# A change to a kernel

A Trainium2 kernel in raw Bass. Each change is traced through the code before it is run; then its result is given, and at the end why.

## The inputs

From the reference program:

~~~python
D_MODEL = 1024
BATCH = 1
SEQ = 128
DEPTH = 1
DEC_BATCH = 1
DEC_SEQ = 512
PAST_LEN = 256
GRID_W = 64
N_HEADS = 8
HEAD_DIM = 64
V_HEAD_DIM = 2 * HEAD_DIM
Q_WIDTH = N_HEADS * 2 * HEAD_DIM
ATTN_WIDTH = N_HEADS * V_HEAD_DIM
ROPE_AXIS_DIM = HEAD_DIM // 2
ROPE_BASE = 10000.0
Q_BLOCK = 128
CHUNK = 128
GMLP_WIDTH = D_MODEL
N_GMLP_GROUPS = 8
GMLP_GROUP_DIM = GMLP_WIDTH // N_GMLP_GROUPS
N_EXPERTS = 16
EC_CAPACITY_FACTOR = 2
D_EXPERT = 2048
IN_WIDTH = 2 * Q_WIDTH + ATTN_WIDTH + 2 * GMLP_WIDTH + 2 * D_MODEL
EPS = 1e-6
kernel_name = "hybrid_diffattn_gmlp_ecmoe_prefix_step"
_drawn_inputs = setup_inputs
def setup_inputs(seed: int = 0) -> dict:
    key = jax.random.key(seed)
    ks = jax.random.split(key, 32)
    f32 = jnp.float32
    nrm = lambda k, shape, s: jax.random.normal(k, shape, f32) * s
    D = D_MODEL
    return {
        'x_prompt': nrm(ks[0], (BATCH, SEQ, D), 1.0),
        'x_sample': nrm(ks[1], (DEC_BATCH, DEC_SEQ, D), 1.0),
        'cache_k': nrm(ks[2], (DEC_BATCH, DEPTH, PAST_LEN, N_HEADS, 2, HEAD_DIM), 1.0),
        'cache_v': nrm(ks[3], (DEC_BATCH, DEPTH, PAST_LEN, N_HEADS, V_HEAD_DIM), 1.0),
        'c': nrm(ks[4], (DEC_BATCH, D), 1.0),
        'c_ctx': nrm(ks[5], (D,), 1.0),
        'w_ada': nrm(ks[6], (DEPTH, D, 6 * D), D ** -0.5),
        'b_ada': nrm(ks[7], (DEPTH, 6 * D), 0.02),
        'norm1_g': 1.0 + nrm(ks[8], (DEPTH, D), 0.02),
        'norm2_g': 1.0 + nrm(ks[9], (DEPTH, D), 0.02),
        'w_in': nrm(ks[10], (DEPTH, D, IN_WIDTH), D ** -0.5),
        'q_norm_g': 1.0 + nrm(ks[11], (DEPTH, HEAD_DIM), 0.02),
        'k_norm_g': 1.0 + nrm(ks[12], (DEPTH, HEAD_DIM), 0.02),
        'lambda_q1': nrm(ks[13], (DEPTH, HEAD_DIM), 0.1),
        'lambda_k1': nrm(ks[14], (DEPTH, HEAD_DIM), 0.1),
        'lambda_q2': nrm(ks[15], (DEPTH, HEAD_DIM), 0.1),
        'lambda_k2': nrm(ks[16], (DEPTH, HEAD_DIM), 0.1),
        'subln_g': 1.0 + nrm(ks[17], (DEPTH, V_HEAD_DIM), 0.02),
        'gmlp_ln_g': 1.0 + nrm(ks[18], (DEPTH, GMLP_WIDTH), 0.02),
        'gmlp_ln_b': nrm(ks[19], (DEPTH, GMLP_WIDTH), 0.02),
        'w_spatial': nrm(ks[20], (DEPTH, N_GMLP_GROUPS, CHUNK, CHUNK), CHUNK ** -0.5),
        'b_spatial': 1.0 + nrm(ks[21], (DEPTH, N_GMLP_GROUPS, CHUNK), 0.02),
        'w_out': nrm(ks[22], (DEPTH, D, D), D ** -0.5),
        'w_router': nrm(ks[23], (DEPTH, D, N_EXPERTS), D ** -0.5),
        'w_gate_e': nrm(ks[24], (DEPTH, N_EXPERTS, D, D_EXPERT), D ** -0.5),
        'w_up_e': nrm(ks[25], (DEPTH, N_EXPERTS, D, D_EXPERT), D ** -0.5),
        'w_down_e': nrm(ks[26], (DEPTH, N_EXPERTS, D_EXPERT, D), D_EXPERT ** -0.5),
    }
def setup_inputs(seed=0):
    import zlib
    import numpy as np
    out = dict(_drawn_inputs(seed))
    spreads = {}
    factors = {'norm1_g': 3.367,
     'norm2_g': 2.952,
     'q_norm_g': 8.0,
     'k_norm_g': 3.112,
     'lambda_q1': 4.781,
     'lambda_k1': 5.044,
     'lambda_q2': 4.768,
     'lambda_k2': 4.994,
     'subln_g': 3.882,
     'gmlp_ln_g': 5.567,
     'gmlp_ln_b': 5.296,
     'b_spatial': 4.607}
    for name, (base, spread) in spreads.items():
        noise = np.random.default_rng([zlib.crc32(name.encode()), seed]).standard_normal(out[name].shape)
        drawn = base * np.exp(spread * noise) if base else spread * noise
        out[name] = __import__('jax').numpy.asarray(drawn.astype(out[name].dtype))
    for name, factor in factors.items():
        out[name] = (out[name] * factor).astype(out[name].dtype)
    return out
~~~

## The kernel

This version passes the check below. Parts that the changes do not touch are left out, as marked.

~~~python
from contextlib import ExitStack
import numpy as np
import concourse.bass as bass
from concourse import mybir
F32 = mybir.dt.float32
F32R = mybir.dt.float32r
U32 = mybir.dt.uint32
ALU = mybir.AluOpType
ACT = mybir.ActivationFunctionType
AX = mybir.AxisListType
P = 128
D = 1024
KT = D // P
LAT = 512
CTX = 128
NL = LAT // P
NT = NL + CTX // P
# ... lines 18 to 23 left out
G = 8
E = 16
FE = 2048
CAP_L = 2 * LAT // E
# ... lines 28 to 32 left out
CW = 512
CK = 4
# ... lines 35 to 60 left out
    before = [m for m in range(n) if RAW_SLOT[m] == RAW_SLOT[n]]
# ... lines 62 to 74 left out
    before = [m for m in SPLIT[:SPLIT_AT[n]] if split_slot(m) == split_slot(n)]
# ... lines 76 to 87 left out
NROWS = 40 + 6 * KT
# ... lines 89 to 117 left out
def unit_groups(u):
    h, t = u // NT, u % NT
    own = groups_a(u - 2) if u >= 2 else []
# ... lines 121 to 143 left out
STRIP = 32
COLS_X = CAP_L + STRIP
PARTS_X = COLS_X // STRIP
QUARTER = D // 4
# ... lines 148 to 153 stand in the diff
PLACE = {t: p for p, t in enumerate(ORDER)}
def second_halves():
    first = ORDER[0]
    steps = [("C", 0), ("N", first, 0), ("W", first, 1), ("X", first, 0), ("X", ORDER[1], 0), ("N", first, 1), ("R", first)]
    for p in range(1, NL):
        t, before = ORDER[p], ORDER[p - 1]
        steps += [("X", before, 1), ("S", before), ("N", t, 0), ("W", t, 1), ("L", before), ("N", t, 1)]
        if p < NL - 1:
            steps += [("P", before), ("R", t), ("X", ORDER[p + 1], 0)]
# ... lines 163 to 177 stand in the diff
GROUP = [range(NL), range(NL, NT)]
# ... lines 179 to 187 stand in the diff
    before = [p for m, p in enumerate(P2[:n]) if bank2(m) == bank2(n)]
    return before[-1] if before else None
def emptier(p):
    return "act" if p[0] == "X" else "context" if p[0] == "W" and p[1] == NL else "dve"
# ... lines 192 to 194 left out
def constants():
    half = HD // 4
# ... lines 197 to 202 left out
    sin = np.zeros((TOK, HD), np.float32)
    cos[:LAT] = np.cos(ang)
    sin[:LAT] = np.sin(ang) * sign
    rope = np.stack([a.reshape(NT, P, HD).transpose(1, 0, 2) for a in (cos, sin)], axis=1)
    ident = np.eye(P, dtype=np.float32)
    hilo = np.zeros((P, 2), np.float32)
    for strip in range(4):
        hilo[32 * strip:32 * strip + 2] = np.eye(2, dtype=np.float32)
# ... lines 211 to 217 stand in the diff
        return nc.dram_tensor(name, shape, F32, kind="Internal").ap()
    q_d, k_d, v_d = (scratch(n, [TOK, D]) for n in ("q_scr", "k_scr", "v_scr"))
    xn_d = [scratch("xn_scr_l", [LAT, D]), scratch("xn_scr_c", [CTX, D])]
    gate_d = scratch("gate_scr", [2, 2, D])
    w_ada = A["w_ada"].rearrange("z k n -> (z k) n")
    w_in = A["w_in"].rearrange("z k n -> (z k) n")
    w_out = A["w_out"].rearrange("z k n -> (z k) n")
    w_gate = A["w_gate_e"].rearrange("z e (k p) n -> (z e) p k n", p=P)
# ... lines 226 to 249 left out
    def expert_buffer(i):
        return raw_slot(EXPERT_SLOT[i % NEX]).rearrange("p a n -> p (a n)")
# ... lines 252 to 254 left out
    def place(name, shape, dt=F32, offset=None):
        size = 4 * int(np.prod(shape[1:]))
        o = at[0] if offset is None else offset
        assert o + size <= end, (name, o + size - end)
        if offset is None:
            at[0] += (size + 31) // 32 * 32
        return nc.alloc_sbuf_tensor_at(name, list(shape), dt, offset=o)
# ... lines 262 to 269 left out
    ident = place("ident_sb", [P, P])
# ... lines 271 to 275 left out
    root = place("root", [P, 40])
    rstd = place("rstd", [P, 40])
    newton = place("newton", [P, 40])
# ... lines 279 to 285 stand in the diff
    wspT = place("wspT", [P, G, P])
    bstat = place("bstat", [P, NT, 2, 6])
    mv = place("mv", [P, NT, 2])
# ... lines 289 to 295 left out
    WORK = at[0]
# ... lines 297 to 302 left out
    rows = place("rows", [NROWS, P], offset=WORK + 4 * NT * D + 4096)
# ... lines 304 to 346 left out
    x2 = place("x2", [P, NT, D], offset=WORK)
# ... lines 348 to 358 left out
    older = place("older", [P, E])
# ... lines 360 to 362 left out
    gate_l = place("gate_l", [2 * E, 2 * CAP_L])
    idx_ul = place("idx_ul", [2 * E, CAP_L], U32)
    idx_fl = place("idx_fl", [2 * E, 2 * CAP_L])
    gate_r = place("gate_r", [2 * E, 2 * CAP_L])
    idx_rl = place("idx_rl", [2 * E, 2 * CAP_L])
    gate_x = place("gate_x", [E, CAP_C])
    gate_sx = place("gate_sx", [E, 4, STRIP])
    idx_ux = place("idx_ux", [E, CAP_C], U32)
# ... lines 371 to 376 stand in the diff
    amp_x = place("amp_x", [P, KT, COLS_X])
    shift_x = place("shift_x", [P, KT, COLS_X])
    gate2_l = place("gate2_l", [P, CW])
# ... lines 380 to 382 left out
    xm = place("xm", [P, KT, COLS_X])
    assert at[0] <= LOW
    at[0] = KEEP
    xe = place("xe", [P, KT, COLS_X])
    hT = place("hT", [P, 3, FE // P, STRIP])
    sg = place("sg", [P, 3, CW])
# ... lines 389 to 394 stand in the diff
    assert at[0] <= WORK - 512
    xg = place("xg", [P, PARTS_X, QUARTER], offset=WORK)
    xt = place("xt", [P, PARTS_X, KT, STRIP], offset=WORK + 4 * COLS_X * KT)
# ... lines 398 to 400 left out
    bank_all = nc.alloc_psum_tensor("banks", [P, 8, CW], F32)
    def bank(i):
        return bank_all[:, i, :]
    with ctx:
        def sem(name):
            return ctx.enter_context(nc.semaphore(name))
        def sems(names):
            return [sem(n) for n in names.split()]
        raw_in = [sem(f"raw_in{i}") for i in range(NRAWE + NOWN)]
        hi_done, lo_done, chunk_read = sems("hi_done lo_done chunk_read")
        dve_self, pool_self = sems("dve_self pool_self")
        rows_in, const_in, lam_in, wsp_in, ln_in, wr_in = sems("rows_in const_in lam_in wsp_in ln_in wr_in")
        x_load = [sem(f"x_load{t}") for t in range(NT)]
        rowsT_done, cols_ready, cond_ready, lam_sums, lam_exps = sems("rowsT_done cols_ready cond_ready lam_sums lam_exps")
        var_ready, log_ready, root_done = sems("var_ready log_ready root_done")
        ssum_ready, xn_ready, amp_ready, h_hi_ready, h_ready, k_hi, k_lo = sems("ssum_ready xn_ready amp_ready h_hi_ready h_ready k_hi k_lo")
        ada_done, m4_ready, conv_done, conv_ready = sems("ada_done m4_ready conv_done conv_ready")
        grow_out = [sem(f"grow_out{i}") for i in range(2)]
        piece_done, piece_out_act, piece_out_dve = sems("piece_done piece_out_act piece_out_dve")
        tab_ready, wspT_done, wspT_ready = sems("tab_ready wspT_done wspT_ready")
        sq_free, rstd_ready, swp_ready, qk_ready = sems("sq_free rstd_ready swp_ready qk_ready")
        qk_out = [sem(f"qk_out{i}") for i in range(2)]
        stage_out = [sem(f"stage_out{i}") for i in range(NSTAGE)]
        stage_mul, zn_pre, zn_ready = sems("stage_mul zn_pre zn_ready")
        qk_in, v_in = sem("qk_in"), [sem(f"v_in{i}") for i in range(2)]
        half_done, gate_out, gate_mul = sems("half_done gate_out gate_mul")
        tr_done, qk_hi = sems("tr_done qk_hi")
        tr_emptied = {"qk": sem("qk_lo"), "a": sem("aT_ready")}
        sc_done, max_done, exp_done = ([sem(f"{n}{i}") for i in range(2)] for n in ("sc_done", "max_done", "exp_done"))
        a_done, pv_done, o_ready, osq_ready, og_ready = sems("a_done pv_done o_ready osq_ready og_ready")
        merged, mhi_ready, gate1_in, x2_first, x2_ready, x2_sq, xn2_ready, x2_out = sems("merged mhi_ready gate1_in x2_first x2_ready x2_sq xn2_ready x2_out")
        xn_out = [sem(f"xn_out{i}") for i in range(2)]
        x2_in = [sem(f"x2_in{t}") for t in range(NT)]
        p2_done, p2_emptied, p2_out_act, p2_out_context, rstd2_ready, wrs_ready, ones_ready = sems("p2_done p2_emptied p2_out_act p2_out_context rstd2_ready wrs_ready ones_ready")
        p2_out = {"dve": p2_emptied, "act": p2_out_act, "context": p2_out_context}
# ... lines 436 to 442 stand in the diff
        block = ctx.enter_context(nc.Block(no_gpsimd_drain=True))
        def qk_parts(h, first, ps):
            p = h % 2
# ... lines 446 to 453 left out
        def wait_read(eng, n):
            b = n // 2
            kind, j = BLOCKS[b]
            if kind == "wo":
                eng.wait_ge(p2_done, P2.index(("W", ORDER[-1] if j else NT - 1, j)) + 1)
# ... lines 459 to 465 left out
        def wait_emptied(eng, step):
            who, count = emptied_piece2(P2.index(step))
            eng.wait_ge(p2_out[who], count)
        @block.sync
        def _(sp):
# ... lines 471 to 477 left out
            def load_expert(i):
                slot = EXPERT_SLOT[i]
                sp.dma_start(expert_buffer(i), expert_source(0, i)).then_inc(raw_in[slot], 16)
# ... lines 481 to 485 left out
            for i, name in enumerate(["lambda_q1", "lambda_k1", "lambda_q2", "lambda_k2"]):
                sp.dma_start(lamv[:, i, :], A[name].broadcast_to([P, HD])).then_inc(lam_in, 16)
            sp.dma_start(g_sub[:, :], A["subln_g"].broadcast_to([P, VD])).then_inc(lam_in, 16)
            for i, name in enumerate(["q_norm_g", "k_norm_g"]):
                sp.dma_start(tab[:, i, :, :, :].rearrange("p a t d -> p (a t d)"), A["rope"]).then_inc(lam_in, 16)
                sp.dma_start(gain[:, i, :], A[name].broadcast_to([P, HD])).then_inc(lam_in, 16)
            sp.dma_start(w_sp[:, :, :], A["w_spatial"].rearrange("z g p q -> p (z g) q")).then_inc(wsp_in, 16)
            sp.dma_start(w_r[:, :, :], A["w_router"].rearrange("z (k p) e -> p (z k) e", p=P)).then_inc(wr_in, 16)
# ... lines 494 to 527 left out
            for i in range(2):
                sp.dma_start(gate1[:, i, :], gate_d[i, 0:1, :].broadcast_to([P, D])).then_inc(gate1_in, 16)
            for t in range(NT):
                sp.wait_ge(merged, t + 1)
                sp.dma_start(x2[:, t, :], x_l[:, t, :] if t < NL else x_c[:, 0, :]).then_inc(x2_in[t], 16)
# ... lines 533 to 539 left out
            def store_tile(t):
                p = PLACE[t]
                sp.wait_ge(x2_ready, p + 1)
                sp.dma_start(y_l[:, t, :] if t < NL else y_c[:, 0, :], x2[:, t, :]).then_inc(x2_out if t < NL else x2c_out, 16)
                sp.wait_ge(xn2_ready, p + 1)
                sp.dma_start(xn_d[0][t * P:(t + 1) * P, :] if t < NL else xn_d[1], xn[p % 2][:, :]).then_inc(xn_out[p % 2], 16)
            for t in range(NL):
                store_tile(t)
            sp.wait_ge(p2_done, P2.index(("W", NL, 0)) + 1)
            for i in range(3, 7):
                load_expert(i)
            sp.wait_ge(p2_done, P2.index(("W", NL, 1)) + 1)
# ... lines 552 to 558 stand in the diff
                sp.dma_start(gate2_l[CAP_L * i:CAP_L * i + CAP_L, :], gate_d[0, 1:2, CW * i:CW * i + CW].broadcast_to([CAP_L, CW])).then_inc(gate2_in, 16)
            for i in range(4):
                c = slice(CW // 2 * i, CW // 2 * i + CW // 2)
                sp.dma_start(gate2_c[STRIP * i:STRIP * i + STRIP, :], gate_d[1, 1:2, c].broadcast_to([STRIP, CW // 2])).then_inc(gate2_in, 16)
            def expert_loads(e, last):
                for i in range(EC):
# ... lines 565 to 570 left out
                    sp.wait_ge(chunk_read, e * EC + (i + 1))
                    sp.dma_start(expert_buffer(j % EC), src).then_inc(raw_in[EXPERT_SLOT[j % NEX]], 16)
# ... lines 573 to 577 left out
        def _(act):
# ... lines 579 to 590 left out
            for i, name in enumerate(["c", "c_ctx", "norm1_g", "norm2_g"]):
                v = A[name]
                flat = v.rearrange("(k p) -> k p", p=P) if len(v.shape) == 1 else v.rearrange("z (k p) -> (z k) p", p=P)
                act.dma_start(rows[8 * i:8 * i + 8, :], flat).then_inc(rows_in, 16)
            act.dma_start(rows[32:40, :], A["b_spatial"].rearrange("z g p -> (z g) p")).then_inc(rows_in, 16)
            act.dma_start(rows[40:NROWS, :], A["b_ada"].rearrange("z (k p) -> (z k) p", p=P)).then_inc(rows_in, 16)
            act.dma_start(ident[:, :], A["ident"]).then_inc(rows_in, 16)
            def take_ada(a):
# ... lines 599 to 602 left out
                nc.scalar.activation(m4[:, i % 2, :], bank(ada_bank(a)), ACT.Copy).then_inc(m4_ready, 1)
# ... lines 604 to 618 left out
            def first_hi(k):
                n = 2 * FIRST_K
                act.wait_ge(raw_in[RAW_SLOT[n]], raw_count(n))
                nc.scalar.activation(w_hi[:, split_slot(n), k], raw_slot(RAW_SLOT[n])[:, k], ACT.Copy).then_inc(*((k_hi, 1) if k < CK - 1 else (hi_done, 1)))
# ... lines 623 to 626 left out
            act.dma_start(hilo[:, :], A["hilo"]).then_inc(const_in, 16)
            act.dma_start(pick[:, :, :].rearrange("p a b -> p (a b)"), A["pick"]).then_inc(const_in, 16)
            act.dma_start(b12[:, :], A["b_ada"].rearrange("z (a n) -> (z a) n", n=CW)).then_inc(const_in, 16)
            act.dma_start(quarter[:, :], A["quarter"]).then_inc(quarter_in, 16)
# ... lines 631 to 745 left out
            for u in range(NU):
                own, qk = unit_groups(u)
# ... lines 748 to 836 left out
        def _(dve):
# ... lines 838 to 971 left out
            nc.vector.tensor_reduce(lam[:, 0:2], lamv[:, :, :].rearrange("p (a b) d -> p a b d", b=2)[:, :, 0, :], axis=AX.X,
                                    op=ALU.add).then_inc(lam_sums, 1)
            spatial(0)
            for b in range(FIRST_K, FIRST_B):
# ... lines 976 to 1001 left out
                if (kind, j) == ("v", 1):
# ... lines 1003 to 1005 left out
                    nc.vector.tensor_scalar(var[:, 0:NT], mv[:, :, 1], EPS, None, ALU.add).then_inc(var_ready, 1)
# ... lines 1007 to 1030 left out
                if b == SPATIAL_AFTER:
                    for i in range(2 * NT):
# ... lines 1033 to 1037 left out
                        nc.vector.tensor_tensor(w, bank(n % RING).rearrange("p (g c) -> p g c", c=P), bias, ALU.add).then_inc(piece_out_dve, 1)
                    dve.wait_ge(piece_out_dve, emptied_before(PIECE_AT["sp", 2 * NT - 1] + 1, "dve"))
            link(amplitude(amp2, 3, 24, 0, KT))
            def combine(u):
# ... lines 1042 to 1048 left out
                nc.vector.scalar_tensor_tensor(out=p_0[:, p, 0:nk], in0=p_1[:, p, 0:nk], scalar=rin[:, 1:2], in1=p_0[:, p, 0:nk],
                                               op0=ALU.mult, op1=ALU.add).then_inc(a_done, 1)
            def gated(m):
# ... lines 1052 to 1057 left out
                nc.vector.scalar_tensor_tensor(out=w, in0=gate_s[:, t, :], scalar=1.0, in1=w, op0=ALU.add, op1=ALU.mult).then_inc(gate_mul, 1)
            def router_weights():
# ... lines 1060 to 1063 left out
                nc.vector.tensor_reduce(cpart[:, :, :], w_rc[:, :, :, :].rearrange("p c k e -> p c e k"), axis=AX.X, op=ALU.add).then_inc(wrs_ready, 1)
# ... lines 1065 to 1080 left out
            def heads_ask(first, last):
                c = slice(first * H, last * H)
                dve.wait_ge(osq_ready, NU - NT + last)
                nc.vector.tensor_scalar(var[:, c], var[:, c], 1.0 / VD, EPS, ALU.mult, ALU.add).then_inc(var_ready, 1)
# ... lines 1085 to 1088 left out
            for u in range(NU):
                own, qk = unit_groups(u)
# ... lines 1091 to 1117 left out
            def piece2(step):
                n = P2.index(step)
                dve.wait_ge(p2_done, n + 1)
                return bank(bank2(n))
            def output_half(t, half):
# ... lines 1123 to 1125 left out
                ps = piece2(("W", t, half))
                c = slice(half * CW, (half + 1) * CW)
                s = (t + half) % 2
                own = xw[:, s * CW:s * CW + CW]
# ... lines 1130 to 1154 stand in the diff
                    nc.vector.memset(gate_sx[:, :, :], 0.0)
                    link(nc.vector.memset(idx_sx[:, :, :], 0.0))
                    nc.vector.tensor_copy(cst[:, :, :].rearrange("p c e -> p (c e)"), piece2(("C", t, 0))[:, 0:2 * E]).then_inc(p2_emptied, 1)
                    wait_emptied(dve, ("C", t, 0))
# ... lines 1159 to 1172 left out
                elif what == "T":
                    for half in range(2):
# ... lines 1175 to 1177 left out
                        nc.vector.tensor_tensor(m_lo[:, t, c, :], ps.rearrange("p (k t) -> p k t", k=4), m_hi[:, t, c, :],
                                                ALU.subtract).then_inc(p2_emptied, 1)
                elif what == "W":
                    if t < NL:
                        output_half(t, half[0])
                elif what == "V":
                    output_half(NL, t)
# ... lines 1185 to 1192 stand in the diff
                    part = newton[:, 24 + t:25 + t]
                    if half[0] == 0:
                        link(nc.vector.tensor_scalar(part, newton[:, 8 + t:9 + t], 1.0 / D, EPS, ALU.mult, ALU.add))
                    else:
                        nc.vector.tensor_scalar(var[:, t:t + 1], newton[:, 16 + t:17 + t], 1.0 / D, part, ALU.mult, ALU.add).then_inc(var_ready, 1)
                elif what == "R":
                    finish_rsqrt(1, t, (rstd2_ready, PLACE[t] + 1))
                elif what == "L":
                    g = LG_PLACE[t]
                    nc.vector.scalar_tensor_tensor(out=lg[:, g, :], in0=piece2((what, t, 0))[:, 0:E], scalar=rstd[:, t:t + 1], in1=cst[:, int(t == NL), :],
                                                   op0=ALU.mult, op1=ALU.add).then_inc(p2_emptied, 1)
# ... lines 1204 to 1206 left out
                elif what == "U":
# ... lines 1208 to 1211 left out
                    nc.vector.tensor_tensor(lg[:, g, :], lg[:, g, :], rst[:, g, 3:4].broadcast_to([P, n, E]), ALU.mult).then_inc(aff_ready, 1)
                elif what == "A":
                    ps = piece2((what, t, 0))
                    if t == 0:
                        nc.vector.tensor_copy(affL[0][:, :], ps[0:2 * E, 0:LAT // 2]).then_inc(p2_emptied, 1)
                    else:
                        nc.vector.tensor_copy(affC[0][:, :], ps[0:E, 0:CTX]).then_inc(p2_emptied, 1)
                    wait_emptied(dve, (what, t, 0))
                elif what == "K":
# ... lines 1221 to 1229 left out
                    elif latent:
                        nc.vector.tensor_copy(gate_l[:, CAP_L:], gate_l[:, 0:CAP_L])
                        nc.vector.tensor_copy(twice(gate_r), again(gate_l[:, 0:CAP_L][:, ::-1])).then_inc(top_ready, 1)
# ... lines 1233 to 1235 left out
                    else:
# ... lines 1237 to 1241 left out
                        last.then_inc(idx_ready, 1)
                elif what == "J" and t == 0:
# ... lines 1244 to 1247 left out
                    nc.vector.tensor_scalar(others[:, :], chosen[:, :], -1.0, 1.0, ALU.mult, ALU.add)
                    nc.vector.tensor_tensor(gate_l2[:, :], gate_a, older[:, :], ALU.max).then_inc(p2_emptied, 1)
                    wait_emptied(dve, (what, t, 0))
                elif what == "J":
                    ps = piece2((what, t, 0))
                    idx_a, idx_b = ps[:, 0:E], ps[:, 3 * E:4 * E]
                    nc.vector.tensor_tensor(chosen[:, :], idx_a, chosen[:, :], ALU.mult)
# ... lines 1255 to 1260 stand in the diff
                    last.then_inc(p2_emptied, 1)
                elif what == "F":
                    ps = piece2(("F", 0, 0))
                    nc.vector.tensor_scalar(idx_g[2][:, :], ps[:, 0:E], 4.0, quarter[:, 0:1], ALU.mult, ALU.add).then_inc(idxg_ready, 1)
                    for i in range(4):
# ... lines 1266 to 1272 stand in the diff
            wait_emptied(dve, P2[-1])
            def col(a, x):
                return a[:, x:x + 1] if isinstance(x, int) else a[:, bass.ds(x, 1)]
            def gated_output(e, first, last):
                if last:
                    dve.wait_ge(context_done, 1)
                else:
                    dve.wait_ge(chunk_read, e * EC + EC)
# ... lines 1281 to 1291 left out
            def expert(e, first, last):
                for n, part in enumerate(PARTS):
                    if n < 2:
                        dve.wait_ge(up_done, e * 2 + (n + 1))
                    else:
                        dve.wait_ge(chunk_read, e * EC + ES)
                    dve.wait_ge(sg_ready, e * 3 + (n + 1))
                    in_turn = lambda a: a.rearrange("p (f j a) -> p f a j", j=STRIP, a=2)
                    nc.vector.tensor_tensor(hid[:, part, :].rearrange("p (f a j) -> p f a j", j=STRIP, a=2), in_turn(bank(3 + part)),
                                            in_turn(sg[:, part, :]), ALU.mult).then_inc(hid_ready, 1)
                    if n != 1:
                        dve.wait_ge(hid_ready, e * 3 + (n + 1))
                        parts = slice(2, 3) if part == 2 else slice(0, 2)
                        nc.vector.transpose(hT[:, parts, :, :].rearrange("p a f t -> p (a f t)"),
# ... lines 1306 to 1312 stand in the diff
                expert(e, False, False)
            expert(E - 1, False, True)
        @block.gpsimd
        def _(pool):
# ... lines 1317 to 1326 left out
            def swapped_part(i):
# ... lines 1328 to 1332 left out
                nc.gpsimd.tensor_tensor(v, v, rstd[:, 0:8 * NT].unsqueeze(2).broadcast_to([P, 8 * NT, HD]), ALU.mult).then_inc(pool_self, 1)
# ... lines 1334 to 1353 left out
            for b in range(4, FIRST_B):
# ... lines 1355 to 1364 left out
                if (kind, j) == ("zv", 0):
# ... lines 1366 to 1368 left out
                    pool.dma_start(ln_g[:, :], A["gmlp_ln_g"].broadcast_to([P, D])).then_inc(ln_in, 16)
                    pool.dma_start(ln_b[:, :], A["gmlp_ln_b"].broadcast_to([P, D])).then_inc(ln_in, 16)
                if kind == "v":
                    for t in range(NT):
                        if j == 1:
                            pool.wait_ge(zn_pre, t + 1)
                            nc.gpsimd.tensor_tensor(ob[:, t, :], ob[:, t, :], ln_b[:, :], ALU.add).then_inc(zn_ready, 1)
# ... lines 1376 to 1382 left out
            for u in range(NU):
                h, t = u // NT, u % NT
                pool.wait_ge(o_ready, u + 1)
# ... lines 1386 to 1395 stand in the diff
                pool.wait_ge(yeg_ready, 2 * e + 1)
                if e >= 1:
                    pool.wait_ge(yc_added, 64 * e)
                for i in range(4):
                    pool.indirect_dma_start(y_quarter, bass.IndirectOffsetOnAxis(ap=idx_c[i][:, e:e + 1], axis=0),
                                            yeg_c[STRIP * i:STRIP * i + CAP_C, :], None, compute_op=ALU.add).then_inc(yc_added, 16)
                pool.wait_ge(yeg_ready, 2 * e + 2)
                if e >= 1:
                    pool.wait_ge(yl_added, 16 * e)
# ... lines 1405 to 1424 stand in the diff
                scatter(e)
            pool.wait_ge(yl_added, 16 * E)
            pool.wait_ge(yc_added, 64 * E)
        @block.tensor
        def _(pe):
# ... lines 1430 to 1477 left out
            nc.tensor.transpose(bank(7)[:, 0:NROWS], rows[:, :], ident[0:NROWS, 0:NROWS]).then_inc(rowsT_done, 1)
            pe.wait_ge(cond_ready, 1)
            def meanwhile(count, b):
                for _ in range(count):
                    nc.tensor.transpose(bank(b)[:, 0:P], ident[:, :], ident[:, :])
            def first_products(kk, tiles):
                n = 2 * FIRST_K + kk // CK
                if tiles[0] == 0:
                    pe.wait_ge(*((k_lo, kk + 1) if kk < CK - 1 else (lo_done, kk // CK + 1)))
# ... lines 1487 to 1644 left out
            for u in range(NU):
                own, qk = unit_groups(u)
# ... lines 1647 to 1662 left out
            def piece2(step):
                n = P2.index(step)
                before = before_on_bank2(n)
                if before is not None:
                    wait_emptied(pe, before)
                return bank(bank2(n))
            def finished(step, last):
                assert P2[made[0]] == step, (made[0], step)
                made[0] += 1
                last.then_inc(p2_done, 1)
            def output_part(step, first, last_k):
                _, t, j = step
                b = FIRST_WO + j
                if first == 0:
                    piece2(step)
                ps = bank(bank2(P2.index(step)))
                for kk in range(first, last_k):
                    n, k = 2 * b + kk // CK, kk % CK
                    if j == 0 and k == 0:
                        wait_emptied(pe, ("T", t, kk // CK))
                    if t == (ORDER[0] if j else 0) and k == 0:
                        pe.wait_ge(lo_done, SPLIT_AT[n] + 1)
                    last = split3(ps, m_hi[:, t, kk, :], m_lo[:, t, kk, :], w_hi[:, split_slot(n), k, :],
                                  w_lo[:, split_slot(n), k, :], kk == 0, kk == KT - 1)
                if last_k == KT:
                    finished(step, last)
            for s in range(2):
                pe.wait_ge(exp_done[s], NU)
# ... lines 1691 to 1697 stand in the diff
                        ps = piece2((what, t, half))
                        for i in range(4):
                            k = 4 * half + i
# ... lines 1701 to 1709 stand in the diff
                        pe.wait_ge(x2_ready, PLACE[t] + 1)
                    ps = piece2((what, t, half))
                    for i in range(4):
                        k = 4 * half + i
                        last = nc.tensor.transpose(ps[:, i * P:(i + 1) * P], x2[:, t, k * P:(k + 1) * P], ident[:, :])
                    finished((what, t, half), last)
                elif what == "L":
# ... lines 1717 to 1719 left out
                    for k in range(KT):
                        if k % 4 == 0:
                            wait_emptied(pe, ("X", t, k // 4))
# ... lines 1723 to 1739 left out
                elif what == "J":
# ... lines 1741 to 1745 left out
                    nc.tensor.transpose(ps[:, 0:2 * E], a[:, :], ident[0:2 * E, 0:2 * E])
                    last = nc.tensor.transpose(ps[:, 2 * E:4 * E], b[:, :], ident[0:2 * E, 0:2 * E])
                    finished((what, t, 0), last)
                elif what == "F":
                    pe.wait_ge(idx_ready, 1)
                    ps = piece2((what, t, 0))
# ... lines 1752 to 1757 stand in the diff
                    ps = piece2((what, t, 0))
# ... lines 1759 to 1770 stand in the diff
                    done = nc.tensor.matmul(out(i), left(i), right(i), start=first, stop=last)
                return done
            def strip(b, i, width):
                return bank(b)[STRIP * i:STRIP * i + STRIP, 0:width]
            def hidden_part(b, part, k, w):
                squares = w.rearrange("p (f s j) -> p s f j", s=4, j=2 * STRIP)
                return in_strips(lambda i: strip(b + part, i, CW).rearrange("p (f j) -> p f j", j=2 * STRIP),
                                 lambda i: xe[:, k, STRIP * part:STRIP * part + STRIP], lambda i: squares[:, i], k == 0, k == KT - 1)
# ... lines 1779 to 1783 left out
                                 lambda i: w[:, CW * (i // 2):CW * (i // 2) + CW], f == 0, f == FE // P - 1)
            def down_rows(f):
                return expert_buffer(ES + f // 2)[:, D * (f % 2):D * (f % 2) + D]
            def first_gate():
# ... lines 1788 to 1803 stand in the diff
                        last = down(f, down_rows(f))
                    return last
                for i in range(EC - ES):
# ... lines 1807 to 1817 left out
            def expert(e, first, last_e):
                if first:
                    first_gate()
                for i in range(KT if first else 0, ES):
                    if not first and i == 0:
                        pe.wait_ge(xe_ready, e * 2 + 2)
# ... lines 1824 to 1829 left out
                    last.then_inc(chunk_read, 1)
# ... lines 1831 to 1841 left out
                for f in range(FE // P):
# ... lines 1843 to 1847 left out
                    if f % 2 == 1:
                        last.then_inc(chunk_read, 1)
# ... lines 1850 to 1871 left out
~~~

## The check

Each version is built for the chip and then run in the instruction-level simulator with its race detector on. The run must end, and the outputs must be finite and agree with the reference within bounds. A version can fail by a data race, a semaphore race, a deadlock, NaN or inf, wrong values, a read of memory that it has not written, or a refusal by the build. The simulator fills memory that was never written with NaN and refuses most reads of bytes that still belong to an earlier tile.

## Change 1, to the kernel above

~~~diff
--- before.py
+++ after.py
@@ -148,6 +148,7 @@
 PARTS = (2, 0, 1)
 AHEAD = 6
 LAST_AHEAD = 2
+FIRST_CONTEXT = 2
 EXPERT_SLOT = [2, 0, 1] + [NRAWE + i for i in range(4, 8)] + list(range(NRAW, NRAWE)) + [NRAWE + 2, NRAWE + 3]
 NEX = len(EXPERT_SLOT)
 ORDER = list(range(NT))
@@ -163,15 +164,16 @@
     last = ORDER[NL - 1]
     return steps + [("X", last, 1), ("R", last), ("P", before), ("L", last), ("P", last), ("U", 0), ("A", 0), ("S", last)]
 def context_behind():
-    steps = [("W", NL, 0), ("W", NL, 1), ("D", 0)] + [("K", i) for i in range(CAP_L // 8)] + [("J", 0), ("J", 1), ("G", 0)]
+    steps = [("W", NL, 0), ("W", NL, 1), ("D", 0)] + [("K", i) for i in range(CAP_L // 8)] + [("J", 0), ("J", 1)]
     steps += [("V", 0), ("V", 1), ("N", NL, 0), ("X", NL, 0), ("N", NL, 1), ("X", NL, 1), ("R", NL), ("S", NL), ("L", NL), ("P", NL)]
-    return steps + [("E", 0), ("U", 1), ("A", 1), ("K", CAP_L // 8), ("K", CAP_L // 8 + 1), ("F", 0), ("E", 1)]
+    return steps + [("U", 1), ("A", 1), ("K", CAP_L // 8), ("K", CAP_L // 8 + 1), ("E", 0), ("Y", 0), ("Z", 0), ("F", 0), ("G", 0)]
 STEPS = [("M", 0), ("T", 0), ("O", 0), ("Q", 0), ("B", 0), ("Q", 1), ("M", 1), ("W", 0, 0), ("T", 1), ("H", 0), ("M", 2), ("T", 2), ("M", 3), ("W", 1, 0), ("T", 3), ("M", 4),
          ("W", 2, 0), ("T", 4), ("B", 1), ("W", 3, 0), ("B", 2)] + second_halves() + context_behind()
 BEFORE = {("T", 2): ("W", 1, 0), ("T", 3): ("W", 2, 0), ("T", 4): ("W", 3, 0), ("A", 0): ("W", NL, 0)}
 BEFORE.update({("X", ORDER[p - 1], 1): ("W", ORDER[p], 1) for p in range(1, NL)})
 SQUARES = [step[1:] for step in STEPS if step[0] == "N"]
-MEANWHILE = {"J": 16, "E": 8}
+MEANWHILE = {"J": 16, "X": 12, "E": 8}
+AHEAD_OF_A = 1
 EARLY_TILES = 1
 ROUTER_UNIT = 5
 LG_PLACE = [0, 2, 1, 3, 4]
@@ -179,9 +181,10 @@
 def pieces_of(step):
     if step[0] in "WX":
         return [step]
-    return [(step[0], step[1], i) for i in range({"C": 1, "T": 2, "L": 1, "A": 1, "J": 1, "F": 1, "G": 1}.get(step[0], 0))]
+    return [(step[0], step[1], i) for i in range({"C": 1, "T": 2, "L": 1, "A": 1, "J": 1, "F": 1, "G": 1, "Y": 1, "Z": 1}.get(step[0], 0))]
 P2 = [p for step in STEPS for p in pieces_of(step)]
-P2_BANK = {("L", NL, 0): 5, ("A", 1, 0): 6, ("F", 0, 0): 7}
+P2_BANK = {("L", NL, 0): 5, ("Y", 0, 0): 4, ("Z", 0, 0): 3, ("G", 0, 0): 3, ("A", 1, 0): 5, ("F", 0, 0): 4}
+ROW_BANK = (7, 6)
 def bank2(n):
     return P2_BANK.get(P2[n], n % RING)
 def before_on_bank2(n):
@@ -211,7 +214,7 @@
     pick = np.zeros((P, 12, 2), np.float32)
     for a in range(12):
         pick[a, a] = 1.0
-    quarter = np.repeat(np.arange(4, dtype=np.float32), P // 4)[:, None]
+    quarter = np.stack([np.repeat(np.arange(4, dtype=np.float32), P // 4), np.arange(P, dtype=np.float32)], axis=1)
     return {"rope": rope.reshape(P, -1), "ident": ident, "hilo": hilo, "pick": pick.reshape(P, -1), "quarter": quarter}
 def trunk_program(nc, A, O_y, O_ys, O_k, O_v):
     def scratch(name, shape):
@@ -279,7 +282,7 @@
     lam = place("lam", [P, 8])
     w_r = place("w_r", [P, KT, E])
     g_sub = place("g_sub", [P, VD])
-    quarter = place("quarter_sb", [P, 1])
+    quarter = place("quarter_sb", [P, 2])
     KEEP = at[0]
     tab = place("tab", [P, 2, 2, NT, HD])
     gain = place("gain", [P, 2, HD])
@@ -371,6 +374,9 @@
     idx_fx = place("idx_fx", [E, CAP_C])
     idx_sx = place("idx_sx", [E, 4, STRIP])
     assert at[0] <= WORK - 512
+    xrow = place("xrow", [CAP_L, D], offset=WORK)
+    first_row = place("first_row", [E, P], offset=WORK - 4 * NT * CW + 2048)
+    chosen_x = place("chosen_x", [P, STRIP], offset=WORK - 4 * NT * CW + 2560)
     spread = place("spread", [P, 2, P], offset=WORK - 4 * NT * CW + 1024)
     at[0] = MID
     raw_x = place("raw_x", [P, NRAWX, CK, CW])
@@ -389,6 +395,7 @@
     hid = place("hid", [P, 3, CW])
     idx_g = [place(f"idx_g{g}", [P, E], U32) for g in range(PARTS_X)]
     idx_l = place("idx_l", [P, E], U32)
+    idx_row = place("idx_row", [CAP_L, E], U32)
     idx_c = [place(f"idx_c{i}", [CAP_C, E], U32) for i in range(4)]
     gate_l2 = place("gate_l2", [P, E])
     gate_c4 = place("gate_c4", [P, E])
@@ -436,7 +443,9 @@
         lgb_ready, lge_ready, aff_ready, top_ready, idx_ready, idxg_ready = sems("lgb_ready lge_ready aff_ready top_ready idx_ready idxg_ready")
         ampx_ready, xg_in, xt_done, xm_done = sems("ampx_ready xg_in xt_done xm_done")
         quarter_in, older_ready, spread_ready = sems("quarter_in older_ready spread_ready")
-        xtc_done, xmc_done, xec_ready, x2c_out = sems("xtc_done xmc_done xec_ready x2c_out")
+        xec_ready, x2c_out = sems("xec_ready x2c_out")
+        xrow_in, xrow_done, xrow_mul, row_ready = sems("xrow_in xrow_done xrow_mul row_ready")
+        first_ready = sem("first_ready")
         xe_ready, sg_ready, up_done, hid_ready, ht_ready = sems("xe_ready sg_ready up_done hid_ready ht_ready")
         yeg_ready, gate2_in = sems("yeg_ready gate2_in")
         context_done, latent_done, yl_added, yc_added = sems("context_done latent_done yl_added yc_added")
@@ -552,7 +561,7 @@
             for i in range(7, 10):
                 load_expert(i)
             store_tile(NL)
-            sp.wait_ge(xg_in, 16 * (PARTS_X - 1))
+            sp.wait_ge(xrow_in, 16)
             for i in range(10, NEX):
                 load_expert(i)
             for i in range(2):
@@ -1130,25 +1139,29 @@
                 nc.vector.tensor_tensor(own, ps, gate1[:, int(t == NL), c], ALU.mult).then_inc(p2_emptied if t < NL else p2_out_context, 1)
                 wait_emptied(dve, ("W", t, half))
                 nc.vector.tensor_tensor(x2[:, t, c], x2[:, t, c], own, ALU.add).then_inc((x2_first, x2_ready)[half], 1)
-            def tokens_modulated(e, half, groups):
+            def tokens_modulated(e, half):
                 if half == 0:
-                    dve.wait_ge(xg_in, e * (16 * PARTS_X) + 16 * groups[-1] + 16)
+                    dve.wait_ge(xg_in, e * (16 * PARTS_X))
                 c = slice(half * 4 * STRIP, (half + 1) * 4 * STRIP)
                 k = slice(4 * half, 4 * half + 4)
-                g, own = slice(groups[0], groups[-1] + 1), slice(STRIP * groups[0], STRIP * groups[-1] + STRIP)
-                nc.vector.transpose(xt[:, g, k, :].rearrange("p g k t -> p g (k t)"), xg[:, g, c]).then_inc(xt_done, 1)
-                dve.wait_ge(xt_done, e * 2 + (half + 1))
-                parts = lambda a: a[:, k, own].rearrange("p k (g t) -> p k g t", t=STRIP)
-                nc.vector.tensor_tensor(parts(xm), xt[:, g, k, :].rearrange("p g k t -> p k g t"), parts(amp_x), ALU.mult).then_inc(xm_done, 1)
-                dve.wait_ge(xm_done, e * 2 + (half + 1))
+                nc.vector.transpose(xt[:, :, k, :].rearrange("p g k t -> p g (k t)"), xg[:, :, c]).then_inc(xt_done, 1)
+                dve.wait_ge(xt_done, e * 2 + (half - 1))
+                parts = lambda a: a[:, k, :].rearrange("p k (g t) -> p k g t", t=STRIP)
+                nc.vector.tensor_tensor(parts(xm), xt[:, :, k, :].rearrange("p g k t -> p k g t"), parts(amp_x), ALU.mult).then_inc(xm_done, 1)
+                dve.wait_ge(xm_done, e * 2 + (half - 1))
+                nc.vector.tensor_tensor(xe[:, k, :], xm[:, k, :], shift_x[:, k, :], ALU.add).then_inc(xe_ready, 1)
+            def first_latents_modulated(half):
+                k, own = slice(4 * half, 4 * half + 4), slice(0, CAP_L)
+                dve.wait_ge(xrow_done, half + 1)
+                rows = bank(ROW_BANK[half])[:, 0:CAP_L * 4].rearrange("p (k t) -> p k t", k=4)
+                nc.vector.tensor_tensor(xm[:, k, own], rows, amp_x[:, k, own], ALU.mult).then_inc(xrow_mul, 1)
+                dve.wait_ge(xrow_mul, half + 1)
                 nc.vector.tensor_tensor(xe[:, k, own], xm[:, k, own], shift_x[:, k, own], ALU.add).then_inc(xe_ready, 1)
             def first_context_modulated():
-                g, own = PARTS_X - 1, slice(CAP_L, COLS_X)
-                dve.wait_ge(xg_in, 16 * PARTS_X)
-                nc.vector.transpose(xt[:, g, :, :].rearrange("p k t -> p (k t)"), xg[:, g, :]).then_inc(xtc_done, 1)
-                dve.wait_ge(xtc_done, 1)
-                nc.vector.tensor_tensor(xm[:, :, own], xt[:, g, :, :], amp_x[:, :, own], ALU.mult).then_inc(xmc_done, 1)
-                dve.wait_ge(xmc_done, 1)
+                own = slice(CAP_L, COLS_X)
+                sums = piece2(("Z", 0, 0))[:, 0:KT * STRIP].rearrange("p (k t) -> p k t", k=KT)
+                nc.vector.tensor_tensor(xm[:, :, own], sums, amp_x[:, :, own], ALU.mult).then_inc(p2_emptied, 1)
+                wait_emptied(dve, ("Z", 0, 0))
                 nc.vector.tensor_tensor(xe[:, :, own], xm[:, :, own], shift_x[:, :, own], ALU.add).then_inc(xec_ready, 1)
             for what, t, *half in STEPS:
                 if what == "C":
@@ -1185,8 +1198,11 @@
                 elif what == "E" and t == 0:
                     dve.wait_ge(ampx_ready, 4)
                     for half in range(2):
-                        tokens_modulated(0, half, range(PARTS_X - 1))
-                elif what == "E":
+                        first_latents_modulated(half)
+                elif what == "Y":
+                    dve.wait_ge(quarter_in, 16)
+                    nc.vector.tensor_scalar(chosen_x[:, :], piece2(("Y", 0, 0))[:, 0:STRIP], quarter[:, 1:2], rstd[:, NL:NT], ALU.is_equal, ALU.mult).then_inc(p2_emptied, 1)
+                elif what == "Z":
                     first_context_modulated()
                 elif what == "N":
                     dve.wait_ge(x2_sq, SQUARES.index((t, half[0])) + 1)
@@ -1255,6 +1271,7 @@
                     link(nc.vector.scalar_tensor_tensor(out=others[:, :], in0=idx_b, scalar=float(LAT // 2), in1=others[:, :], op0=ALU.add, op1=ALU.mult))
                     nc.vector.tensor_tensor(older[:, :], chosen[:, :], others[:, :], ALU.add).then_inc(older_ready, 1)
                     dve.wait_ge(older_ready, 1)
+                    nc.vector.tensor_copy(idx_row[:, :], older[0:CAP_L, :]).then_inc(row_ready, 1)
                     for i in range(2):
                         rows = slice(CAP_L * i, CAP_L * i + CAP_L)
                         last = nc.vector.tensor_scalar(idx_l[rows, :], older[rows, :], 2.0, float(i), ALU.mult, ALU.add)
@@ -1266,7 +1283,6 @@
                         nc.vector.tensor_scalar(idx_c[i][:, :], ps[0:CAP_C, 0:E], 4.0, float(i), ALU.mult, ALU.add)
                     nc.vector.tensor_copy(gate_c4[:, :], ps[:, E:2 * E]).then_inc(p2_emptied, 1)
                 elif what == "G":
-                    dve.wait_ge(quarter_in, 16)
                     ps = piece2(("G", 0, 0))
                     nc.vector.tensor_scalar(idx_g[0][:, :], ps[:, 0:E], 4.0, quarter[:, 0:1], ALU.mult, ALU.add).then_inc(idxg_ready, 1)
                     nc.vector.tensor_scalar(idx_g[1][:, :], ps[:, E:2 * E], 4.0, quarter[:, 0:1], ALU.mult, ALU.add).then_inc(p2_emptied, 1)
@@ -1306,7 +1322,7 @@
                                             hid[:, parts, :].rearrange("p a n -> p (a n)")).then_inc(ht_ready, 1)
                 if not last:
                     for half in range(2):
-                        tokens_modulated(e + 1, half, range(PARTS_X))
+                        tokens_modulated(e + 1, half)
                 gated_output(e, first, last)
             expert(0, True, False)
             with dve.Fori(1, E - 1) as e:
@@ -1386,10 +1402,10 @@
                 w = o_t[:, t, h * P:(h + 1) * P]
                 nc.gpsimd.tensor_tensor(w, w, g_sub[:, :], ALU.mult).then_inc(og_ready, 1)
             def gather(e, groups):
-                if e >= 1:
-                    pool.wait_ge(xt_done, 2 * e)
+                if e >= 2:
+                    pool.wait_ge(xt_done, 2 * e - 2)
                 if e == 1:
-                    pool.wait_ge(xtc_done, 1)
+                    pool.wait_ge(xrow_done, 2)
                 for g in groups:
                     pool.indirect_dma_start(xg[:, g, :], None, xn_quarter[g // (PARTS_X - 1)], bass.IndirectOffsetOnAxis(ap=idx_g[g][:, e:e + 1], axis=0)).then_inc(xg_in, 16)
             def scatter(e):
@@ -1405,20 +1421,19 @@
                 pool.indirect_dma_start(y_half, bass.IndirectOffsetOnAxis(ap=idx_l[:, e:e + 1], axis=0), yeg_l[:, :], None,
                                         compute_op=ALU.add).then_inc(yl_added, 16)
             pool.wait_ge(merged, NT)
+            nc.gpsimd.tensor_copy(first_row[:, :], ident[0:E, 0:1].broadcast_to([E, P])).then_inc(first_ready, 1)
             for g in range(2):
                 nc.gpsimd.tensor_copy(spread[:, g, :].rearrange("p (q t) -> p q t", q=4),
                                       ident[:, STRIP * g:STRIP * g + STRIP].unsqueeze(1).broadcast_to([P, 4, STRIP])).then_inc(spread_ready, 1)
             for i in range(2):
                 pool.wait_ge(xn_out[i], 16 * (NL // 2))
             pool.wait_ge(x2_out, 16 * NL)
-            pool.wait_ge(idxg_ready, 1)
-            wait_emptied(pool, ("G", 0, 0))
-            gather(0, range(PARTS_X - 1))
+            pool.wait_ge(row_ready, 1)
+            pool.indirect_dma_start(xrow[:, :], None, xn_d[0], bass.IndirectOffsetOnAxis(ap=idx_row[:, 0:1], axis=0)).then_inc(xrow_in, 16)
             pool.wait_ge(xn_out[PLACE[NL] % 2], 16 * (NL // 2 + 1))
             pool.wait_ge(x2c_out, 16)
-            pool.wait_ge(idxg_ready, 2)
             wait_emptied(pool, ("F", 0, 0))
-            gather(0, range(PARTS_X - 1, PARTS_X))
+            wait_emptied(pool, ("G", 0, 0))
             for e in range(E):
                 if e + 1 < E:
                     gather(e + 1, range(PARTS_X))
@@ -1691,7 +1706,7 @@
             def stage_step(step):
                 what, t, *half = step
                 if step in BEFORE:
-                    output_part(BEFORE[step], 0, CK)
+                    output_part(BEFORE[step], 0, AHEAD_OF_A if what == "A" else CK)
                 if what == "T":
                     pe.wait_ge(merged, t + 1)
                     for half in range(2):
@@ -1701,9 +1716,11 @@
                             last = nc.tensor.transpose(ps[:, i * P:(i + 1) * P], o_t[:, t, k * P:(k + 1) * P], ident[:, :])
                         finished((what, t, half), last)
                 elif what == "W":
-                    output_part(step, CK if step in BEFORE.values() else 0, KT)
+                    output_part(step, AHEAD_OF_A if step == BEFORE["A", 0] else CK if step in BEFORE.values() else 0, KT)
                 elif what == "X":
                     half = half[0]
+                    if (t, half) == (NL, 0):
+                        meanwhile(MEANWHILE["X"], ROW_BANK[0])
                     if half == 0:
                         pe.wait_ge(x2_first, t + 1)
                     else:
@@ -1752,6 +1769,28 @@
                     nc.tensor.transpose(ps[:, 0:E], idx_sx[:, :, :].rearrange("e a t -> e (a t)"), ident[0:E, 0:E])
                     last = nc.tensor.transpose(ps[:, E:2 * E], gate_sx[:, :, :].rearrange("e a t -> e (a t)"), ident[0:E, 0:E])
                     finished((what, t, 0), last)
+                elif what == "E" and t == 0:
+                    meanwhile(MEANWHILE["E"], ROW_BANK[0])
+                    pe.wait_ge(xrow_in, 16)
+                    for k in range(KT):
+                        for i in range(4):
+                            c = QUARTER * i + STRIP * k
+                            last = nc.tensor.matmul(bank(ROW_BANK[k // 4])[STRIP * i:STRIP * i + STRIP, CAP_L * (k % 4):CAP_L * (k % 4) + CAP_L], xrow[:, c:c + STRIP],
+                                                    ident[0:CAP_L, 0:CAP_L], start=True, stop=True)
+                        if k % 4 == 3:
+                            last.then_inc(xrow_done, 1)
+                elif what == "Y":
+                    pe.wait_ge(first_ready, 1)
+                    pe.wait_ge(idx_ready, 1)
+                    ps = piece2((what, t, 0))
+                    last = nc.tensor.matmul(ps[:, 0:STRIP], first_row[:, :], idx_sx[:, 0, :], start=True, stop=True)
+                    finished((what, t, 0), last)
+                elif what == "Z":
+                    wait_emptied(pe, ("Y", 0, 0))
+                    ps = piece2((what, t, 0))
+                    for k in range(KT):
+                        last = nc.tensor.matmul(ps[:, STRIP * k:STRIP * k + STRIP], x2[:, NL, k * P:(k + 1) * P], chosen_x[:, :], start=True, stop=True)
+                    finished((what, t, 0), last)
                 elif what == "G":
                     pe.wait_ge(spread_ready, 2)
                     pe.wait_ge(older_ready, 1)
@@ -1759,12 +1798,11 @@
                     for g in range(2):
                         last = nc.tensor.matmul(ps[:, g * E:(g + 1) * E], spread[:, g, :], older[:, :], start=True, stop=True)
                     finished((what, t, 0), last)
-            late = [("A", 1), ("F", 0)]
+            late = [("Y", 0), ("Z", 0), ("F", 0), ("G", 0)]
             for step in STEPS:
                 if step not in late:
                     stage_step(step)
-            meanwhile(MEANWHILE["E"], 7)
-            for step in (("X", NL, 1), ("W", NL, 1), ("G", 0, 0)):
+            for step in (("X", NL, 1), ("W", NL, 1), ("A", 1, 0)):
                 wait_emptied(pe, step)
             def in_strips(out, left, right, first, last):
                 for i in range(4):
@@ -1788,16 +1826,23 @@
                 for i in range(KT):
                     if i in (0, 4):
                         pe.wait_ge(xe_ready, i // 4 + 1)
+                    if i == 0:
+                        stage_step(("Y", 0))
                     if i == 1:
-                        stage_step(("A", 1))
-                    if i == 4:
-                        stage_step(("F", 0))
+                        stage_step(("Z", 0))
                     pe.wait_ge(*expert_loaded(0, i))
                     for part in range(2):
-                        hidden_part(0, part, i, expert_buffer(i))
-                pe.wait_ge(xec_ready, 1)
-                for i in range(KT):
-                    hidden_part(0, 2, i, expert_buffer(i)).then_inc(chunk_read, 1)
+                        last = hidden_part(0, part, i, expert_buffer(i))
+                    if i == FIRST_CONTEXT:
+                        pe.wait_ge(xec_ready, 1)
+                    if i >= FIRST_CONTEXT:
+                        for j in range(i + 1) if i == FIRST_CONTEXT else [i]:
+                            hidden_part(0, 2, j, expert_buffer(j)).then_inc(chunk_read, 1)
+                    if i == FIRST_CONTEXT:
+                        stage_step(("F", 0))
+                        stage_step(("G", 0))
+                wait_emptied(pe, ("F", 0, 0))
+                wait_emptied(pe, ("G", 0, 0))
             def last_down(e):
                 def down_chunk(down, i):
                     for f in (2 * i, 2 * i + 1):
~~~

### Trace

1. The diff in order.
- `FIRST_CONTEXT = 2` is new. STEPS drops ("E",1), moves ("G",0) to the end, puts ("E",0) after the context K steps, and adds Y and Z.
- MEANWHILE gains X, `AHEAD_OF_A = 1` is new, and pieces_of gains Y and Z.
- P2_BANK: Y 4, Z 3, G 3, A1 5, F 4. ROW_BANK is (7, 6).
- `quarter` becomes [P,2].
- New tiles are xrow (at WORK), first_row, chosen_x and idx_row.
- Semaphores: xtc_done and xmc_done go; xrow_in, xrow_done, xrow_mul, row_ready and first_ready come.
- SP waits on xrow_in instead of xg_in.
- DVE: tokens_modulated is rebased; first_latents_modulated and Y are new; first_context_modulated reads Z.
- Pool: gather thresholds change, first_row is written, one row gather is added, and the idxg_ready waits go.
- PE: E, Y and Z are added, the late list changes, and first_gate is interleaved.

2. Are the rebased counts off by two? The wait is `xt_done, e * 2 + (half - 1)`. Expert 0 no longer calls tokens_modulated, so the first transpose is e=1, half 0, and the wait is 1 after one increment. For e=1, half 1 it is 2; for e=8, half 0 it is 15, with 14 earlier increments plus its own; for e=15, half 1 it is 30. xm_done follows the same sums. xg_in: PARTS_X = 96/32 = 3, and the first three gathers belong to e=1, giving 48 = 1*48. e=15 needs 720, which is 15*48. xe_ready still receives two from E0, so expert e waits on 2e+2 as before. The counts agree.

3. Is the gather's reuse of xg protected? For e=2 it waits xt_done 2, the two transposes of e=1; for e=15, 28. For e=1 xg overlays xrow (xg is 3*256*4 = 3072 bytes, xrow 4096, both at WORK), and `pool.wait_ge(xrow_done, 2)` waits for PE's last read. xt starts at WORK+3072 and overlaps xrow's last 1024 bytes, but its first write follows the e=1 gather. Ordered.

4. Does xrow overwrite a live x2? xrow covers x2 tile 0. Pool has waited for x2_out 64 and both xn_out counts, so the store and the xn stores are finished. PE's X transposes of tile 0 feed the router and hence J, whose later row_ready is waited on. x2[:, NL, :], read by Z, is at WORK+16384, past xg and xt (which end at WORK+6144).

5. Could SP's earlier loads 10 and up strike x2 NL? They are issued after `store_tile(NL)` without waiting for its completion, before and after the change. A slot over x2 NL would already meet that store before the change. The slots' addresses are left out; printed lines show no new overlap.

6. Piece order. Counting P2: T0 is 0 and 1, A0 is 31, W40 32, W41 33, J0 34, J1 35, X40 36, X41 37, L4 38, A1 39, Y 40, Z 41, F 42, G 43. PE runs all non-late steps, then Y at i=0, Z at i=1, F and G at i=2, so `P2[made[0]] == step` holds. DVE follows STEPS in the same order, so emptied counts match. W40 begins before A0 with kk=0 only and resumes at kk=1, because the step equals BEFORE["A",0]; kk=4 still meets the wait on T's second half. No product is skipped.

7. Is any PSUM bank shared without order? The gate uses banks 0, 1, 2 and the up parts 3 to 5. F on 4 follows Y and G on 3 follows Z through before_on_bank2, and first_gate ends with waits on F and G. A1 on 5 is waited on before the gate. ROW_BANK 7 and 6 are written in E without a piece wait. RING is left out: with 7, J0 sits on 6, and xrow_in implies DVE passed J0; with 8, A0 sits on 7 and L3 on 6, both emptied before J. The X fillers on 7 come after J as well. Later use of 7 and 6 follows xe_ready 2. Each holds.

8. E's matmul: lhsT xrow[:, c:c+32] is [64,32], rhs the [64,64] identity, out 32 partitions by 64 columns. Each group is one start/stop matmul. A later start in the same bank and quadrant clears bits, not data, as the Trainium skill's PSUM page says, so earlier columns survive. Partition 32i+j, chunk k, holds position 256i+32k+j, exactly what the old quarter gather and 32-block transpose produced. k=3 and k=7 increment xrow_done.

9. Does Z use another layout? It puts natural feature 128k+p on partition p, unlike position 256i+32k+j. The weights are `(k p) n -> (z e) p k n`, i.e. natural feature 128k+p, so the old path needs xn stored permuted. The lines that write xn are left out; the weight view supports Z.

10. Y and Z values. first_row has row 0 all ones, so every partition sees expert 0's idx_sx[0,0,t]. `is_equal` against quarter[:,1] (0..127) and `mult` by rstd[:, NL] give a scaled selection, and Z yields x2*rstd, the normalised token. Padding columns pick token 0 under zero gates. The two pointer scalars are both F32, and the instruction has one PSUM input: legal. quarter_in is awaited in Y before F and G use column 0.

11. Writers of new names. first_row is awaited by first_ready; idx_sx by idx_ready. chosen_x carries p2_emptied, awaited in Z. idx_row comes from older[0:64], a row number per token, since idx_l doubles the same value on both halves; row_ready is awaited by Pool. xrow is awaited by xrow_in.

12. Are the removed idxg_ready waits missed? Pool still waits for F and G emptied. In each step idx_g is written before the DVE instruction that increments p2_emptied; the Trainium skill's VectorE page says the next operation does not start until the pipe drains, so the later increment covers the earlier write.

13. Space: first_row spans WORK-8192 to -7680, chosen_x to -7552, clear of spread, which ends at WORK-8192. Whether KEEP tiles reach there is not shown. If sg does, it is written after the gate, later than Z and G. quarter stays within its 32-byte padding; idx_row adds 64 bytes.

14. Deadlock? PE at E needs xrow_in, which needs J1 on DVE and Pool's latent waits, all earlier. PE then supplies xrow_done, DVE gives xe_ready 1, PE makes Y, DVE chosen_x, PE Z, DVE xec_ready, awaited at i=2. DVE next wants F, made directly after the i=2 products. Those need loads 0 to 2, and later ones up to 7; SP issues loads 7 to 9 before the xrow_in wait. part 2 at i=2 runs j=0,1,2, then i=3..7, giving eight chunk_read increments. No cycle.

15. No fault appears in printed lines. The riskiest new access is xrow over x2 tile 0 and then xg over xrow, closed by `pool.wait_ge(x2_out, 16 * NL)` with row_ready, and by `pool.wait_ge(xrow_done, 2)`. Doubt remains over unseen placements and the xn permutation. The forecast is a pass.

Verdict before the run: it passes the check (chance of passing: 77 in 100).

### Result

The version passed the check.

## Why change 1 passed

A near version failed with a data race:

~~~text
PsumBankConflict: PSUM bank conflict (core 0): PE WRITE(banks) and the earlier DVE READ(banks) both use PSUM bank 3, partitions 0-31, and nothing orders them: the earlier instruction is DVE instruction #753 and engine PE is only synchronized with DVE instructions through #745.
[cut]
~~~

From that version to this one:

~~~diff
--- before.py
+++ after.py
@@ -1842,4 +1842,6 @@
                         stage_step(("F", 0))
                         stage_step(("G", 0))
+                wait_emptied(pe, ("F", 0, 0))
+                wait_emptied(pe, ("G", 0, 0))
             def last_down(e):
                 def down_chunk(down, i):
~~~

The easiest break is PSUM bank 3. `P2_BANK` puts Z and then G there, and `in_turn(bank(3 + part))` shows the expert's up products land in banks 3 to 5. G is now staged inside `first_gate`, after the products of `i == FIRST_CONTEXT`. The gate products for i from 3 to 7 wait only for loaded weights and, at i = 4, for `xe_ready` 2, which DVE gives before Y, Z, F and G, so PE could start the up products while DVE still reads G.

`wait_emptied(pe, ("G", 0, 0))` prevents this, and its F twin does the same for bank 4.

The near version lacks just these two lines. Its message has PE write bank 3 with DVE known only through #745, while the earlier bank 3 reader is #753. DVE work after Z's `xec_ready` add is one `idx_g[2]`, four `idx_c` and one `gate_c4` for F, then two reads for G: eight instructions, which is 753 - 745. So #745 is likely the `xec_ready` add, the latest DVE instruction that PE's printed waits cover there, and #753 likely the `idx_g[1]` read of G. The PE write is likely the first up product on bank 3, whose line is left out. The rule, that two engines on one bank and quadrant must be ordered, comes from the message and the Trainium skill's PSUM page.

The trace in hindsight. Step 7 decided it: "first_gate ends with waits on F and G" is the very pair of lines the near version lacks, although the up products as rivals are named only as "the up parts 3 to 5".

Step 12 is false in its reason, "does not start until the pipe drains". The Trainium skill's VectorE page calls this a start-to-start gap, "not a data-visibility fence", and says a next op that is not held starts earlier. The run shows the checker accepts the order; for the chip this is not run.

Step 9 rested on left-out lines for the permuted xn; the passing values settle it. Steps 5 and 13 left placements open; the checker found no conflict there.

To carry over. When small PSUM pieces are moved inside another phase of matmuls, list which later matmuls reuse their banks, and find the wait on the reader's last read before the first of those writes.
